# A change to a kernel

A Trainium2 kernel in Tile. Each change is traced through the code before it is run; then its result is given, and at the end why.

## The inputs

From the reference program:

~~~python
D_MODEL = 1024
BATCH = 1
SEQ = 256
DEPTH = 2
GRID_W = 64
CTX_LEN = 256
MIX_HALF = D_MODEL // 2
RET_HEADS = 4
RET_DV = MIX_HALF // RET_HEADS
RET_DK = RET_DV // 2
RET_DECAY_BASE = 5
GLA_HEADS = 4
GLA_DV = MIX_HALF // GLA_HEADS
GLA_DK = GLA_DV // 2
GLA_GATE_RANK = 16
GLA_GATE_TAU = 16.0
SCAN_CHUNK = 64
RET_QK = RET_HEADS * RET_DK
RET_V = RET_HEADS * RET_DV
GLA_QK = GLA_HEADS * GLA_DK
GLA_V = GLA_HEADS * GLA_DV
EVEN_SPLITS = (RET_QK, RET_QK, RET_V, RET_V, GLA_QK, GLA_QK, GLA_V, GLA_V, 2 * GLA_GATE_RANK)
EVEN_PROJ = 2 * RET_QK + 2 * RET_V + 2 * GLA_QK + 2 * GLA_V + 2 * GLA_GATE_RANK
ATT_HEAD_DIM = 64
ATT_Q_HEADS = D_MODEL // ATT_HEAD_DIM
ATT_GROUP = 4
ATT_KV_HEADS = ATT_Q_HEADS // ATT_GROUP
WINDOW = 128
ATT_BLOCK = 128
ATT_QW = ATT_Q_HEADS * ATT_HEAD_DIM
ATT_KVW = ATT_KV_HEADS * ATT_HEAD_DIM
ATT_PROJ = ATT_QW + 2 * ATT_KVW
ROPE_BASE = 10000.0
D_FF = 4 * D_MODEL
DEEPNORM_ALPHA = (2.0 * DEPTH) ** 0.25
LN_EPS = 1e-5
RMS_EPS = 1e-6
def setup_inputs(seed=0):
    out = dict(first_inputs(seed))
    for name, value in second_inputs(seed + 1).items():
        if name != "x":
            out[name + "_2"] = value
    return out
def setup_inputs(seed=0):
    import zlib
    import numpy as np
    out = dict(_drawn_inputs(seed))
    spreads = {}
    factors = {'ev_gla_gk_b': 8.0,
     'ev_gla_norm_g': 8.0,
     'od_sink': 8.0,
     'norm1_g_2': 4.004,
     'norm2_g_2': 7.382,
     'lb_logits_2': 7.178,
     'rec_out_g_2': 8.0,
     'q_norm_g_2': 8.0,
     'k_norm_g_2': 8.0,
     'idx_k_norm_g_2': 6.263,
     'idx_k_norm_b_2': 7.14,
     'attn_out_g_2': 8.0,
     'b_rg_2': 8.0,
     'b_re_2': 28.753}
    for name, (base, spread) in spreads.items():
        noise = np.random.default_rng([zlib.crc32(name.encode()), seed]).standard_normal(out[name].shape)
        drawn = base * np.exp(spread * noise) if base else spread * noise
        out[name] = __import__('jax').numpy.asarray(drawn.astype(out[name].dtype))
    for name, factor in factors.items():
        out[name] = (out[name] * factor).astype(out[name].dtype)
    return out
~~~

## The kernel

This version passes the check below. Parts that the changes do not touch are left out, as marked.

~~~python
import math
from contextlib import ExitStack
import numpy as np
import concourse.bass as bass
import concourse.tile as tile
from concourse import mybir
F32 = mybir.dt.float32
F32R = mybir.dt.float32r
BF = mybir.dt.bfloat16
I32 = mybir.dt.int32
AF = mybir.ActivationFunctionType
OP = mybir.AluOpType
AX = mybir.AxisListType
PS = bass.MemoryType.PSUM
DR = bass.MemoryType.DRAM
# ... lines 16 to 18 left out
def shape_constants():
# ... lines 20 to 58 left out
    for h in (64, 32, 16, 8, 4, 2, 1):
# ... lines 60 to 65 left out
        msk.append((base[:, None] == base[None, :]) & ~second[:, None] & second[None, :])
    msk.append(np.eye(128))
# ... lines 68 to 83 left out
    return {k: np.ascontiguousarray(v, dtype=f) for k, v in c.items()}
CONSTS = shape_constants()
COFF = {}
_o = 0
for _k, _v in CONSTS.items():
# ... lines 89 to 93 left out
def emit(tc, I, out, taps=None, stop=None):
# ... lines 95 to 97 left out
    def nm(p):
        cnt[0] += 1
        return f"{p}{cnt[0]}"
    pe, ve, ac, po, sy = nc.tensor, nc.vector, nc.scalar, nc.gpsimd, nc.sync
    cp = st.enter_context(tc.tile_pool(name="const", bufs=1))
    wr = st.enter_context(tc.tile_pool(name="wraw", bufs=5))
    wh = st.enter_context(tc.tile_pool(name="whi", bufs=4))
    wl = st.enter_context(tc.tile_pool(name="wlo", bufs=4))
    ps_st = st.enter_context(ExitStack())
    psum = {}
    def psum_tags(**tags):
        ps_st.pop_all().close()
        psum["pool"] = ps_st.enter_context(tc.tile_pool(name=nm("psum"), bufs=1, space=PS))
        psum["tags"] = tags
    def pst(tag, shape=(128, 512)):
        return psum["pool"].tile(list(shape), F32, name=nm(tag + "_"), tag=tag, bufs=psum["tags"][tag])
    dp = st.enter_context(tc.tile_pool(name="dram", bufs=1, space=DR))
    ap_ = st.enter_context(tc.tile_pool(name="act", bufs=1))
# ... lines 116 to 122 stand in the diff
        return ap_.tile(list(shape), dt, name=nm("e2_"), tag="e2", bufs=NB["e2"])
    def t1(dt=F32, shape=(128, 256)):
        return ap_.tile(list(shape), dt, name=nm("t1_"), tag="t1", bufs=NB["t1"])
    def t4(dt=F32, shape=(128, 1024)):
        return ap_.tile(list(shape), dt, name=nm("t4_"), tag="b4", bufs=NB["b4"])
    def sm(shape=(128, 16), dt=F32):
        return ap_.tile(list(shape), dt, name=nm("sm_"), tag="sm", bufs=NB["sm"])
# ... lines 130 to 134 left out
    CT = {}
    def cload(names, eng=None):
        for n in names:
            o, w = COFF[n]
            CT[n] = cp.tile([128, w], F32, name="c_" + n)
# ... lines 140 to 149 left out
    cload(["ident", "sel"])
    ident = CT["ident"]
    eps6 = cp.tile([128, 1], F32, name="eps6")
    eps5 = cp.tile([128, 1], F32, name="eps5")
    one = cp.tile([128, 1], F32, name="one")
# ... lines 155 to 157 left out
    mhalf = cp.tile([128, 8], F32, name="mhalf")
# ... lines 159 to 165 left out
    def act(o, i, fn, **k):
        return ac.activation(o, i, fn, **k)
    def split(src, hi, lo, heng=None, leng=None):
        if heng is ve:
            ve.tensor_copy(hi, src)
        else:
            act(hi, src, AF.Copy)
# ... lines 173 to 196 left out
    def h4(dt=F32R):
        return ap_.tile([128, 1024], dt, name=nm("h4_"), tag="b4", bufs=NB["b4"])
    class Opnd:
        def __init__(self, ntok, nk=8):
# ... lines 201 to 203 left out
            self.hi = [h4() for _ in range(g)]
            self.lo = [h4() for _ in range(g)]
# ... lines 206 to 218 left out
        pe.matmul(ps, ah, bh, start=start, stop=False)
        pe.matmul(ps, ah, bl, start=False, stop=False)
        pe.matmul(ps, al, bh, start=False, stop=stop)
    def gemm_f(w2d, c0, ncol, aT, ntok, evac, pairs=False):
        nm_ = ncol // 128
        ps = [mmps((128, ntok)) for _ in range(nm_)]
# ... lines 225 to 234 left out
    def mm_t(ps, aT, tsl, k, w, start, stop, cs=slice(None)):
# ... lines 236 to 239 left out
    def c128(c):
        return slice(c * 128, (c + 1) * 128)
    def gemm_t(w2d, c0, ncol, aT, toks, evac):
        ps = {t: mmps((128, ncol)) for t in toks}
        for half in range(2):
            w = wsplit(wload(kview(w2d, half * 4, 4, c0, ncol)))
            for t in toks:
                for k in range(4):
# ... lines 248 to 258 stand in the diff
    cT1 = cp.tile([128, 8, 32], F32, name="cT1")
    cT2 = cp.tile([128, 8, 32], F32, name="cT2")
    po.memset(cT1, 0.0)
# ... lines 262 to 265 left out
    bcol = cp.tile([128, 3, 48], F32, name="bcol")
    for i in range(3):
        br = t1()[:48, :128]
        bsrc = I["b_mod"][i:i + 1] if i < 2 else I["b_ada_2"]
        ac.dma_start(br, bsrc.rearrange("i (j p) -> (i j) p", p=128))
        ps = xps((128, 48))
        pe.transpose(ps, br, ident[:48, :48])
        ve.tensor_copy(bcol[:, i], ps)
    selr = cp.tile([128, 2, 128], F32, name="selr")
    for r in range(2):
        po.tensor_copy(selr[:, r], CT["sel"][:, r:r + 1].to_broadcast([128, 128]))
# ... lines 277 to 283 stand in the diff
        for half in range(2):
            v = wload(kview(w2d, half * 4, 4, blk * 512, 512))
            for k in range(4):
                pe.matmul(ps[32 * k:32 * k + 32, :], cT[:, half * 4 + k, :], v[:, k, :], start=half == 0,
                          stop=half == 1, skip_group_check=True, tile_position=(0, 32 * k))
        ev = t2()
        act(ev, ps, AF.Copy)
        return ev
    def mods_col(i, blk, ev):
        n = MOD[i][3]
        ps = xps((128, 4, 2))
        for j in range(4):
            pe.matmul(ps[:, j], ev[:, j * 128:(j + 1) * 128], CT["sel"][:, 0:2], start=True, stop=True,
                      skip_group_check=True)
        for r in range(n):
            ve.tensor_tensor(cfm[i][:, r, blk * 4:blk * 4 + 4], ps[:, :, r], bcol[:, i, blk * 4:blk * 4 + 4], op=OP.add)
    def mods_row(i, blk, ev, r, dst):
        b1d = MOD[i][1][blk * 512:(blk + 1) * 512]
        bb = t2()
        po.dma_start(bb, bass.AP(tensor=b1d.tensor, offset=b1d.offset, ap=[[0, 128], [1, 512]]))
# ... lines 304 to 315 stand in the diff
    for s, nme in enumerate(("x", "ctx")):
        for a in range(2):
            t_ = t4()
            ac.dma_start(t_, I[nme][0, a * 128:(a + 1) * 128, :])
            xin.append(t_)
    def affine_split(ps, dst, k, nk, c0, n, sc, bi):
# ... lines 322 to 325 left out
        hi, lo = dst.span(k, nk, c0, c0 + n)
        split(hv, hi, lo, heng=ve)
    def transpose_in(srcs, dst, c0, sc, bi, ks=range(0, 8, 2)):
        for k in ks:
            ps = xps((128, 2, 256))
            for j in range(2):
                for a in range(2):
                    pe.transpose(ps[:, j, a * 128:(a + 1) * 128], srcs[a][:, (k + j) * 128:(k + j + 1) * 128], ident)
            affine_split(ps, dst, k, 2, c0, 256, sc, bi)
    W = I["ev_w_in"][0]
    TOK = (0, 1, 2, 3)
    vb = {}
    s1 = cp.tile([128, 2, 8], F32, name="s1_0")
    hT = Opnd(512)
    vps = {t: mmps() for t in TOK}
    for half in range(2):
        mods(0, half)
        mods(0, 2 + half)
        for r in (1, 0):
            ve.tensor_scalar_add(s1[:, r, 4 * half:4 * half + 4], cfm[0][:, r, 8 + 4 * half:12 + 4 * half], 1.0)
            transpose_in(xin[2 * r:2 * r + 2], hT, 256 * r, s1[:, r], vec(0, 0, r), ks=(4 * half, 4 * half + 2))
        w = wsplit(wload(kview(W, half * 4, 4, 2048, 512)))
        for t in TOK:
            for k in range(4):
                mm_t(vps[t], hT, c128(t), half * 4 + k, w[k], half == 0 and k == 0, half == 1 and k == 3)
    for t in TOK:
# ... lines 352 to 354 left out
        act(vb[t], vps[t], AF.Copy)
# ... lines 356 to 359 left out
    th = cp.tile([128, 8], F32, name="th")
    ac.dma_start(th, bass.AP(tensor=I["ev_ret_theta"].tensor, offset=I["ev_ret_theta"].offset, ap=[[0, 128], [1, 8]]))
    lg = cp.tile([128, 8], F32, name="lg")
    ex, u, mk, num = sm((128, 8)), sm((128, 8)), sm((128, 8)), sm((128, 8))
# ... lines 364 to 366 left out
    ve.tensor_scalar(mk, u, 1.0, None, op0=OP.is_equal)
# ... lines 368 to 373 left out
    qa, ka, qb, kb, va = {}, {}, {}, {}, {}
    def ev_f(dst_q, dst_k, sq, sk):
        big = {}
        def f(m, ps):
            if m % 2 == 0:
                big[0] = t4()
            d = big[0][:, (m % 2) * 512:(m % 2) * 512 + 512]
            if m < 2:
                dst_q[m] = d
                act(d, ps, AF.Copy, scale=sq)
            else:
                dst_k[m - 2] = d
                act(d, ps, AF.Copy, scale=sk)
        return f
    def ev_t(dst):
        big = {}
        def f(t, ps):
            if t % 2 == 0:
                big[0] = t4()
            dst[t] = big[0][:, (t % 2) * 512:(t % 2) * 512 + 512]
            act(dst[t], ps, AF.Copy)
        return f
    gate_dram = dp.tile([2, 512, 512], F32, name="gates")
    def ev_gate(i):
        def f(t, ps):
            g = e2()
            act(g, ps, AF.Tanh, scale=0.5)
            ve.scalar_tensor_tensor(g, g, 1.0, ps, op0=OP.add, op1=OP.mult)
# ... lines 402 to 413 stand in the diff
        if grow is not None:
            po.tensor_tensor(g.rearrange("p (a b) -> p a b", a=4), g.rearrange("p (a b) -> p a b", a=4),
# ... lines 416 to 426 stand in the diff
    def av_ps(A_x, A_c, v, head):
        o = xps((128, 4, 128))
        hs = slice(head * 128, (head + 1) * 128)
        for t in range(4):
            terms = []
            if t < 2:
                for sb in range(2):
                    terms.append((A_x[:, sb, t * 128:(t + 1) * 128], v[sb][:, hs]))
            for sb in range(2):
                terms.append((A_c[sb][:, t * 128:(t + 1) * 128], v[2 + sb][:, hs]))
            for j, (a_, b_) in enumerate(terms):
# ... lines 438 to 441 left out
    lraw = t1(F32, (128, 8, 32))
    sy.dma_start(lraw, kview(W, 0, 8, 3072, 32))
    lrh = t1(F32R, (128, 8, 32))
    lrl = t1(F32R, (128, 8, 32))
    split(lraw, lrh, lrl)
    ps = xps()
    for k in range(8):
        mm3(ps[:32, :], lrh[:, k], lrl[:, k], hT[k][0], hT[k][1], k == 0, k == 7)
    act(lrT[:32, :], ps[:32, :], AF.Copy)
# ... lines 451 to 455 left out
    la = []
    for t in range(4):
# ... lines 458 to 462 left out
        ve.tensor_scalar(mn, zp, 0.0, None, op0=OP.min)
        ve.scalar_tensor_tensor(nab, mn, 2.0, zp, op0=OP.mult, op1=OP.subtract)
        act(nab, nab, AF.Exp)
        act(nab, nab, AF.Ln, bias=one)
# ... lines 467 to 478 stand in the diff
        for d in range(2):
            G = CT["gla_f" if d == 0 else "gla_b"]
            qI, kI = t2(), t2()
            qL, kL, qX, kX = t1(), t1(), t1(), t1()
# ... lines 483 to 485 left out
            for c in (2, 3, 0, 1):
                ps = xps()
                pe.matmul(ps[:, :384], la[c][:, d * 256 + blk * 128:d * 256 + blk * 128 + 128], G, start=True, stop=True)
                E = t2()
                act(E[:, :384], ps[:, :384], AF.Exp)
                act(E[:, 384:], ps[:, :128], AF.Exp, scale=-1.0)
                ve.tensor_mul(qI[:, c128(c)], q[:, c128(c)], E[:, 0:128])
                ve.tensor_mul(kI[:, c128(c)], k[:, c128(c)], E[:, 384:])
                Es[c] = E
            for s in range(2):
                cl, ce = 2 * s + later, 2 * s + early
                po.tensor_mul(qL[:, c128(s)], q[:, c128(cl)], Es[cl][:, 128:256])
                po.tensor_mul(kL[:, c128(s)], k[:, c128(ce)], Es[ce][:, 256:384])
            near, far = early, later
            po.tensor_mul(qX[:, c128(near)], q[:, c128(near)], Es[near][:, 128:256])
            ve.tensor_scalar(qX[:, c128(far)], qL[:, c128(0)], Es[near][:, 128 + el:129 + el], None, op0=OP.mult)
            po.tensor_mul(kX[:, c128(later)], k[:, c128(2 + later)], Es[2 + later][:, 256:384])
            ve.tensor_scalar(kX[:, c128(early)], kL[:, c128(1)], Es[2 + later][:, 128 + el:129 + el], None, op0=OP.mult)
            V.append((qI, kI, qL, kL, qX, kX))
        for hd in range(2):
            head = 2 * blk + hd
# ... lines 507 to 513 left out
            for sb in range(2):
                m(pc[sb][:, 0:256], fkX[pr, c128(sb)], fqX[pr, :], True, False)
                m(pc[sb][:, 0:256], bkX[pr, c128(sb)], bqX[pr, :], False, True)
            for sb in range(2):
                for s in range(2):
                    tgt = pc[sb][:, 256:512] if s else px[:, sb, :]
                    c = 2 * s + sb
                    m(tgt[:, c128(sb)], fkI[pr, c128(c)], fqI[pr, c128(c)])
                    if sb == 0:
                        m(tgt[:, c128(1)], fkL[pr, c128(s)], fqL[pr, c128(s)])
                    else:
                        m(tgt[:, c128(0)], bkL[pr, c128(s)], bqL[pr, c128(s)])
                    m(pb[:, c, :], bkI[pr, c128(c)], bqI[pr, c128(c)])
            Ac = [t2(), t2()]
            Ax = t2((F32), (128, 2, 256))
            for sb in range(2):
                act(Ac[sb], pc[sb], AF.Copy)
            act(Ax, px, AF.Copy)
            for sb in range(2):
# ... lines 533 to 542 stand in the diff
        for hd in range(2):
            head = 2 * blk + hd
            pr = slice(64 * hd, 64 * hd + 64)
            lf, lb = lg[:, head:head + 1], lg[:, 4 + head:5 + head]
# ... lines 547 to 560 left out
            for sb in range(2):
                pc = xps()
                pe.matmul(pc, ka[blk][pr, 256 + 128 * sb:384 + 128 * sb], qa[blk][pr, :], start=True, stop=True)
                ve.tensor_mul(Ac[sb][:, :256], pc[:, :256], DX[:, sb, :])
                ve.tensor_mul(Ac[sb][:, 256:], pc[:, 256:], DI[:, sb, :])
            px = xps((128, 2, 256))
            for sb in range(2):
# ... lines 568 to 578 stand in the diff
    pe.transpose(ps, prow, ident[:64, :64])
    pcol = cp.tile([128, 2, 2, 2, 8], F32, name="pcol")
    ve.tensor_copy(pcol.rearrange("p g i j k -> p (g i j k)"), ps)
    def sc_bias(i, j, cs, cb, name, nrow=2):
        s_ = cp.tile([128, nrow, 8], F32, name=name + "s")
        b_ = cp.tile([128, nrow, 8], F32, name=name + "b")
        for r in range(nrow):
            ve.tensor_scalar_add(b_[:, r], cs[r], 1.0)
            ve.tensor_mul(s_[:, r], b_[:, r], pcol[:, 0, i, j])
# ... lines 588 to 601 stand in the diff
        (eng or po).dma_start(t_, bass.AP(tensor=src_ap.tensor, offset=src_ap.offset, ap=[[0, 128], [1, 1024]]))
        return t_
    def ln_stats(z, bs, hf):
        ve.bn_stats(bs[:, hf], z[:, hf * 512:(hf + 1) * 512])
    def ln_apply(z, bs):
        mv = sm((128, 4))
# ... lines 608 to 612 left out
    def keep_x(z, rows, dst):
        xn = t4()
        po.tensor_tensor(xn, z, rows[0], op=OP.mult)
        po.tensor_tensor(xn, xn, rows[1], op=OP.add)
        po.dma_start(dst, xn)
# ... lines 618 to 620 left out
        ve.tensor_mul(tmp, ps, gate[:, cs])
        ve.scalar_tensor_tensor(z[:, cs], z[:, cs], ALPHA, tmp, op0=OP.mult, op1=OP.add)
    HF = (slice(0, 512), slice(512, 1024))
# ... lines 624 to 629 stand in the diff
        z[t] = t4()
        po.dma_start(z[t], I["x" if t < 2 else "ctx"][0, (t % 2) * 128:(t % 2) * 128 + 128, :])
        bst[t] = sm((128, 2, 6))
    h2T = Opnd(512)
    ps = {t: mmps() for t in (2, 3, 0, 1)}
    for half in (1, 0):
        w = wsplit(wload(kview(Wo, half * 4, 4, 0, 512)))
        for t in (2, 3, 0, 1):
            for k in range(4):
                mm_t(ps[t], yT, c128(t), half * 4 + k, w[k], half == 1 and k == 0, half == 0 and k == 3)
    for t in (2, 3, 0, 1):
        resid_half(ps[t], z[t], g1[t // 2], HF[0], e2())
        ln_stats(z[t], bst[t], 0)
    w = {}
    for half in (1, 0):
        for k, x_ in enumerate(wsplit(wload(kview(Wo, half * 4, 4, 512, 512)))):
            w[half * 4 + k] = x_
    for r in (1, 0):
        for t in (2 * r, 2 * r + 1):
            ps = mmps()
            for j, k in enumerate((4, 5, 6, 7, 0, 1, 2, 3)):
                mm_t(ps, yT, c128(t), k, w[k], j == 0, j == 7)
            resid_half(ps, z[t], g1[r], HF[1], e2())
# ... lines 653 to 657 left out
    for k in range(8):
        tap(f"h2h{k}", h2T[k][0].bitcast(F32))
        tap(f"h2l{k}", h2T[k][1].bitcast(F32))
# ... lines 661 to 680 stand in the diff
    def hidden(ps, hid, j, n):
        r, s = e2()[:, :n], e2()[:, :n]
        act(r, ps, AF.Relu)
# ... lines 684 to 695 left out
    def w2_mm(w, hid, t):
        ps = mmps()
        for k in range(4):
            mm_t(ps, hid, c128(t), k, w[k], k == 0, k == 3)
# ... lines 700 to 702 left out
    ps = [mmps() for _ in range(4)]
# ... lines 704 to 708 left out
    for c in range(1, 9):
        if c < 8:
            hids.append(Opnd(512, nk=4))
        pw = []
        for u in range(2):
# ... lines 714 to 721 left out
            if c == 8:
                pw.append(w)
                continue
            for t in range(4):
# ... lines 726 to 728 left out
                if c == 1:
                    act(acc[t][:, HF[u]], ps, AF.Copy)
                else:
                    ve.tensor_add(acc[t][:, HF[u]], ps, acc[t][:, HF[u]])
# ... lines 733 to 738 stand in the diff
                    xr = t2()
                    po.dma_start(xr, tok_rows(xcres if r else xres, t % 2)[:, cs])
                    po.tensor_tensor(acc[t][:, cs], acc[t][:, cs], g2[r][:, cs], op=OP.mult)
                    ve.scalar_tensor_tensor(acc[t][:, cs], xr, ALPHA, acc[t][:, cs], op0=OP.mult, op1=OP.add)
    while fills:
        fill()
    s1_1, b1_1 = sc_bias(0, 1, [vec(1, 1, r) for r in range(2)], [vec(1, 0, r) for r in range(2)], "ln01")
    xres1 = dp.tile([256, 1024], F32, name="xres1")
    hT = Opnd(512)
    for r in (1, 0):
        for t in (2 * r, 2 * r + 1):
            bs = sm((128, 2, 6))
            for hf in range(2):
                ps = w2_mm(pw[hf], hids[7], t)
                tmp = e2()
                ve.tensor_mul(tmp, ps, g2[r][:, HF[hf]])
# ... lines 755 to 757 left out
        transpose_in([acc[2 * r], acc[2 * r + 1]], hT, 256 * r, s1_1[:, r], b1_1[:, r])
    for a in range(2):
        keep_x(acc[a], lnr, tok_rows(xres1, a))
    for k in range(8):
        tap(f"hh{k}", hT[k][0].bitcast(F32))
        tap(f"hl{k}", hT[k][1].bitcast(F32))
# ... lines 764 to 766 left out
    identb = cp.tile([128, 128], BF, name="identb")
    ve.tensor_copy(identb, ident)
    cload_into(t4(), ["cosk", "sink", "perm", "wm"])
    wmb = cp.tile([128, 2, 128], BF, name="wmb")
    ve.tensor_copy(wmb.rearrange("p a b -> p (a b)"), CT["wm"])
    sinkr = cp.tile([128, 16], F32, name="sinkr")
    po.dma_start(sinkr, bass.AP(tensor=I["od_sink"].tensor, offset=I["od_sink"].offset, ap=[[0, 128], [1, 16]]))
    nsink = cp.tile([128, 16], F32, name="nsink")
# ... lines 775 to 777 left out
    W = I["od_w_qkv"][0]
    def rope(raw, dst):
        ps = xps((128, 256))
        pe.matmul(ps, CT["perm"], raw, start=True, stop=True)
        tmp = t1()
        ve.tensor_mul(tmp, ps, CT["sink"])
        po.tensor_mul(dst, raw, CT["cosk"])
        ve.tensor_add(dst, dst, tmp)
# ... lines 786 to 813 left out
        def ev_q(m, ps, cb=cb):
# ... lines 815 to 896 left out
    W = I["od_w_out"][0]
    def od_out(cb, half):
        r = wr.tile([128, 2048], F32, name=nm("wr_"), tag="wr")
        v = r.rearrange("p (k f) -> p k f", k=4)
        for a in range(2):
            sy.dma_start(v[64 * a:64 * a + 64], bass.AP(
                tensor=W.tensor, offset=W.offset + (half * 512 + a * 256) * 1024 + cb * 512,
                ap=[[1024, 64], [64 * 1024, 4], [1, 512]]))
        return v
    g1 = brow1024(mods_dram[1][0, 2048:3072])
    lnr = [brow1024(I["ln_g"][1, 0]), brow1024(I["ln_b"][1, 0])]
    s2, b2 = sc_bias(1, 0, [vec(1, 4, 0)], [vec(1, 3, 0)], "ln10", nrow=1)
    z, bst = {}, {}
    for t in range(2):
        z[t] = t4()
        po.dma_start(z[t], tok_rows(xres1, t))
        bst[t] = sm((128, 2, 6))
    h2T = Opnd(256)
    xres2 = dp.tile([256, 1024], F32, name="xres2")
    for cb in range(2):
        w = sum([wsplit(od_out(cb, half)) for half in range(2)], [])
        for t in range(2):
            ps = mmps()
            for k in range(8):
                mm_t(ps, aT, c128(t), k, w[k], k == 0, k == 7)
            resid_half(ps, z[t], g1, HF[cb], e2())
            ln_stats(z[t], bst[t], cb)
            if cb == 1:
                tap(f"z1_{t}", z[t])
# ... lines 926 to 932 left out
    for c in range(9):
        pw = []
        for u in range(2):
# ... lines 936 to 943 left out
            if c:
                pw.append(wsplit(wload(kview(W2, (c - 1) * 4, 4, u * 512, 512))))
                if c == 8:
                    continue
                for t in range(2):
                    for k in range(4):
                        mm_t(accp[t, u], hids[c - 1], c128(t), k, pw[u][k], c == 1 and k == 0, False)
    for t in range(2):
# ... lines 952 to 958 stand in the diff
    pe.transpose(ps, n_row, ident[:16, :16])
    ncol = cp.tile([128, 16], F32, name="ncol")
    ve.tensor_copy(ncol, ps)
    sB1 = cp.tile([128, 8], F32, name="sB1")
    sB2 = cp.tile([128, 8], F32, name="sB2")
# ... lines 964 to 966 left out
    g2 = brow1024(mods_dram[1][0, 5120:6144])
    lnr = [brow1024(I["ln_g"][1, 1]), brow1024(I["ln_b"][1, 1])]
    x2 = []
    xs = []
    def rms_rows(x, sq_to):
        ss = sm((128, 1))
        act(sq_to, x, AF.Square, accum_out=ss)
        rsqrt(ss, ss, 1e-6, 1.0 / 1024)
        return ss
    for a in range(2):
# ... lines 977 to 979 left out
        bs = sm((128, 2, 6))
        for hf in range(2):
            resid_half(accp[a, hf], zz, g2, HF[hf], e2())
# ... lines 983 to 986 left out
        x2.append(zz)
        w_ = t4()
        ss = rms_rows(zz, w_)
        ve.tensor_scalar(w_, zz, ss, None, op0=OP.mult)
        xs.append(w_)
    tap("x2", x2[0])
# ... lines 993 to 997 left out
    W = I["w_in_2"][0]
# ... lines 999 to 1008 left out
    sy.dma_start(kraw_, kview(W, 0, 8, 4096, 72))
# ... lines 1010 to 1012 left out
    ps = xps((72, 256))
    for k in range(8):
        mm3(ps, ikh[:, k], ikl[:, k], hB[k][0], hB[k][1], k == 0, k == 7)
    ikw = t1(F32, (72, 256))
    act(ikw, ps, AF.Copy)
    colp = cp.tile([128, 8], F32, name="colp")
    for nme, cc in (("q_norm_g_2", 0), ("k_norm_g_2", 1), ("idx_k_norm_g_2", 2), ("idx_k_norm_b_2", 3)):
# ... lines 1020 to 1026 stand in the diff
    pe.transpose(ps, orow, ident[:8, :8])
    ocol = cp.tile([128, 8], F32, name="ocol")
    ve.tensor_copy(ocol, ps)
    ikT = t1()
    iws = []
    for t in range(2):
        ps = xps((128, 72))
        pe.transpose(ps, ikw[:, t * 128:(t + 1) * 128], ident[:72, :72])
        iw = sm((128, 8))
        act(iw, ps[:, 64:72], AF.Copy, scale=8.0 ** -0.5)
        iws.append(iw)
        bs, mv = sm((128, 6)), sm((128, 2))
# ... lines 1039 to 1041 left out
        n_ = t1()[:, :128]
# ... lines 1043 to 1045 left out
        pe.transpose(ps2, n_, ident)
        act(ikT[:, t * 128:(t + 1) * 128], ps2, AF.Identity, scale=colp[:, 2:3], bias=colp[:, 3:4])
    iqT = t4()
    gemm_f(W, 3584, 512, hB, 256,
           lambda m, ps: act(iqT[:, m * 256:(m + 1) * 256], ps, AF.Copy, scale=0.125))
    M = []
    for tq in range(2):
        nk = 128 * (tq + 1)
        sc = t1()[:, :nk]
        work = t1()[:, :nk]
        per = 512 // nk
        groups = [[2 * (j + i) + o for j in range(per)] for i in range(0, 4, per) for o in range(2)]
        for gi, grp in enumerate(groups):
            ps = xps((128, per, nk))
            for j, hh in enumerate(grp):
# ... lines 1061 to 1065 left out
            for j, hh in enumerate(grp):
                first = admt[:, 0:128] if tq == 0 else admt[:, 128:384]
                ve.scalar_tensor_tensor(sc, r[:, j], iws[tq][:, hh:hh + 1], first if gi == 0 and j == 0 else sc,
                                        op0=OP.mult, op1=OP.add)
        tap(f"score{tq}", sc)
        src = sc
        for rnd in range(8):
            m8 = sm((128, 8))
# ... lines 1074 to 1084 left out
    ve.tensor_tensor(mxl, lbr[0], lbr[1], op=OP.max)
# ... lines 1086 to 1106 left out
        ps = xps((128, 4, 128))
# ... lines 1108 to 1119 left out
    def ev_qk(dst, cc):
        def f(t, ps):
            sq = t2()
            act(sq, ps, AF.Square)
            ss = sm((128, 8))
            ve.tensor_reduce(ss, sq.rearrange("p (h d) -> p h d", h=8), axis=AX.X, op=OP.add)
            rsqrt(ss, ss, 1e-6, 1.0 / 64)
            n_ = t2()
            ve.tensor_tensor(n_.rearrange("p (h d) -> p h d", h=8), ps.rearrange("p (h d) -> p h d", h=8),
                             ss[:, :, None].to_broadcast([128, 8, 64]), op=OP.mult)
            p2 = xps((128, 4, 128))
            for m in range(4):
                pe.transpose(p2[:, m], n_[:, m * 128:(m + 1) * 128], ident)
            act(dst.rearrange("p (m n) -> p m n", m=4)[:, :, t * 128:(t + 1) * 128], p2, AF.Copy,
                scale=colp[:, cc:cc + 1])
# ... lines 1135 to 1146 left out
        ps = xps((128, 4, 128))
# ... lines 1148 to 1155 left out
    for h in range(4):
        Es = []
        for t in range(2):
            E = t4()
            ev = E.rearrange("p (l n) -> p l n", l=8)
# ... lines 1161 to 1203 left out
    for t in range(2):
        sq = t2()
        act(sq, o2[t].rearrange("p a b -> p (a b)"), AF.Square)
        ss = sm((128, 4))
# ... lines 1208 to 1219 left out
    ps = xps((8, 384))
# ... lines 1221 to 1230 left out
    for tq in range(2):
# ... lines 1232 to 1234 left out
        for hh in range(8):
            pr = slice(64 * (hh % 2), 64 * (hh % 2) + 64)
            blk = hh // 2
# ... lines 1238 to 1257 left out
        at = t2()
# ... lines 1259 to 1262 left out
        sq = t2()
        act(sq, at, AF.Square)
        ss = sm((128, 8))
        ve.tensor_reduce(ss, sq.rearrange("p (h d) -> p h d", h=8), axis=AX.X, op=OP.add)
        rsqrt(ss, ss, 1e-6, 1.0 / 64)
        ve.tensor_tensor(at.rearrange("p (h d) -> p h d", h=8), at.rearrange("p (h d) -> p h d", h=8),
                         ss[:, :, None].to_broadcast([128, 8, 64]), op=OP.mult)
        out_T(at, 4, tq)
    W = I["w_out_2"][0]
    g1 = brow1024(mods_dram[2][0, 2048:3072])
    x3, h2r = [None] * 2, []
    for cb in range(2):
        ps = {t: mmps() for t in range(2)}
        cs = slice(cb * 512, (cb + 1) * 512)
        for half in range(2):
            w = wsplit(wload(kview(W, half * 4, 4, cb * 512, 512)))
            for t in range(2):
                for k in range(4):
                    mm_t(ps[t], mixT, c128(t), half * 4 + k, w[k], half == 0 and k == 0, half == 1 and k == 3)
        for t in range(2):
            tmp = t2()
            ve.tensor_mul(tmp, ps[t], g1[:, cs])
            ve.tensor_add(x2[t][:, cs], x2[t][:, cs], tmp)
    x3 = x2
    tap("x3", x3[0])
# ... lines 1288 to 1291 left out
    for t in range(2):
        w_ = t4()
        ss = rms_rows(x3[t], w_)
        ve.tensor_scalar(w_, x3[t], ss, None, op0=OP.mult)
        xs.append(w_)
    hm = [t4() for _ in range(2)]
    for k in range(0, 8, 2):
        ps = xps((128, 2, 256))
        for j in range(2):
            for a in range(2):
                pe.transpose(ps[:, j, a * 128:(a + 1) * 128], xs[a][:, (k + j) * 128:(k + j + 1) * 128], ident)
# ... lines 1303 to 1307 left out
    rws = [brow1024(mods_dram[2][0, 4096:5120]), brow1024(mods_dram[2][0, 3072:4096]), brow1024(I["norm2_g_2"][0])]
    po.tensor_scalar(rws[0], rws[0], 1.0, None, op0=OP.add)
    po.tensor_mul(rws[0], rws[0], rws[2])
    xhl = []
    xs_dram = dp.tile([256, 1024], F32, name="xs_dram")
    for t in range(2):
        po.tensor_mul(xs[t], xs[t], rws[0])
        ve.tensor_add(xs[t], xs[t], rws[1])
        po.dma_start(xs_dram[t * 128:(t + 1) * 128, :], xs[t])
# ... lines 1317 to 1323 stand in the diff
    ac.dma_start(brt[:, 0:4], bass.AP(tensor=I["b_rg_2"].tensor, offset=I["b_rg_2"].offset, ap=[[0, 128], [1, 4]]))
    ac.dma_start(brt[:, 4:20], bass.AP(tensor=I["b_re_2"].tensor, offset=I["b_re_2"].offset, ap=[[0, 128], [1, 16]]))
    ps = xps((20, 256))
    for k in range(8):
        pe.matmul(ps, wg[:, k], hmk[k], start=k == 0, stop=k == 7)
    lgT = t1(F32, (20, 256))
    act(lgT, ps, AF.Copy)
# ... lines 1331 to 1337 stand in the diff
        nonlocal off
        n = int(np.prod(shape))
        v = R_[:, off:off + n]
# ... lines 1341 to 1354 left out
        ve.tensor_reduce(mx, src, axis=AX.X, op=OP.max)
        ve.tensor_tensor(oh, src, mx.to_broadcast([128, 2, 4]), op=OP.is_equal)
        ve.tensor_tensor(oh, oh, tie, op=OP.mult)
        ve.tensor_reduce(tm2, oh, axis=AX.X, op=OP.max)
        ve.tensor_tensor(oh, oh, tm2.to_broadcast([128, 2, 4]), op=OP.is_equal)
# ... lines 1360 to 1362 left out
    ve.tensor_tensor(eg, gl, gm.to_broadcast([128, 2, 4]), op=OP.subtract)
    act(eg, eg, AF.Exp)
    ve.tensor_reduce(gate, eg, axis=AX.X, op=OP.add)
# ... lines 1366 to 1368 left out
    ve.tensor_reduce(ein, em, axis=AX.X, op=OP.add)
    oh1, oh2, m1, m2, e2 = rv("oh1", 2, 4), rv("oh2", 2, 4), rv("m1", 2, 1), rv("m2", 2, 1), rv("e2", 2, 4)
    first_max(ein, oh1, m1)
    ve.scalar_tensor_tensor(e2, oh1, -3.0e38, ein, op0=OP.mult, op1=OP.add)
    first_max(e2, oh2, m2)
    ew, w1_, w2_, comb = rv("ew", 2, 1), rv("w1", 2, 1), rv("w2", 2, 1), rv("comb", 2, 4)
    ve.tensor_tensor(ew, m2, m1, op=OP.subtract)
    act(ew, ew, AF.Exp)
    ve.scalar_tensor_tensor(w1_, ew, 1.0, gate, op0=OP.add, op1=OP.mult)
    ve.reciprocal(w1_, w1_)
    ve.tensor_tensor(w2_, w1_, ew, op=OP.mult)
# ... lines 1380 to 1386 stand in the diff
    pe.matmul(ps[:, 1], CT["lt"], g_oh[:, 1], start=True, stop=False, skip_group_check=True)
    pe.matmul(ps[:, 1], ones, g_oh[:, 0], start=False, stop=True, skip_group_check=True)
    pe.matmul(ps[:, 2], ones, g_oh[:, 0], start=True, stop=False, skip_group_check=True)
    pe.matmul(ps[:, 2], ones, g_oh[:, 1], start=False, stop=True, skip_group_check=True)
    rk4, rank = rv("rk4", 2, 4), rv("rank", 2, 1)
    ve.tensor_tensor(rk4, ps[:, 0:2], g_oh, op=OP.mult)
    ve.tensor_reduce(rank, rk4, axis=AX.X, op=OP.add)
# ... lines 1394 to 1398 left out
    ovi = cp.tile([128, 2], I32, name="ovi")
# ... lines 1400 to 1403 left out
    for t in range(2):
        for g in range(4):
            ve.tensor_scalar(Gv[:, t, g], CT["slot"], rank[:, t], g_oh[:, t, g:g + 1], op0=OP.is_equal, op1=OP.mult)
        act(Gr[:, t * 512:(t + 1) * 512], Gf[:, t * 512:(t + 1) * 512], AF.Copy)
    GT = h4()
    for t in range(2):
        ps = xps((128, 4, 128))
        for g in range(4):
            pe.transpose(ps[:, g], Gv[:, t, g], ident)
        act(GT[:, t * 512:(t + 1) * 512], ps.rearrange("p a b -> p (a b)"), AF.Copy)
    cbs = cp.tile([128, 4, 4], F32, name="cbs")
    ps = xps((128, 4, 4))
# ... lines 1416 to 1420 left out
    for k in range(8):
        for part in range(2):
# ... lines 1423 to 1425 left out
            if part == 0:
                act(xg[k][0], ps, AF.Copy)
            else:
                ve.tensor_copy(xg[k][1], ps)
    acc = [t4() for _ in range(2)]
    def experts(steps):
# ... lines 1432 to 1448 left out
        def down(step, hh, hl_):
            wsrc, _, _, _, gts, e, first = step
# ... lines 1451 to 1480 left out
        for step in steps:
            wsrc, xop, sl, cb, _, e, _ = step
# ... lines 1483 to 1498 left out
    with tc.If(ovn > 0):
# ... lines 1500 to 1502 left out
        o_, _ = COFF["slot"]
# ... lines 1504 to 1510 left out
        ps = xps((128, 256))
# ... lines 1512 to 1515 left out
        ps = xps((128, 4))
# ... lines 1517 to 1539 left out
    g2 = brow1024(mods_dram[2][0, 5120:6144])
# ... lines 1541 to 1547 left out
def kernel(**inputs):
# ... lines 1549 to 1551 left out
    arrays, I = {}, {}
    data = dict(inputs)
    data["consts"] = const_array()
    for name, a in data.items():
        a = np.ascontiguousarray(a)
        arrays[name + "_in"] = a
        I[name] = nc.dram_tensor(name + "_in", a.shape, mybir.dt.from_np(a.dtype), kind="ExternalInput").ap()
# ... lines 1559 to 1563 left out
~~~

## The check

Each version is built for the chip and then run in the instruction-level simulator with its race detector on. The run must end, and the outputs must be finite and agree with the reference within bounds. A version can fail by a data race, a semaphore race, a deadlock, NaN or inf, wrong values, a read of memory that it has not written, or a refusal by the build. The simulator fills memory that was never written with NaN and refuses most reads of bytes that still belong to an earlier tile. Tile gives a tile its slot at its first write; tiles of one tag take their slots in the order in which the code first writes them, while other ready work may be reordered; a deadlock over slots is found when the kernel is built.

## Change 1, to the kernel above

~~~diff
--- before.py
+++ after.py
@@ -116,7 +116,7 @@
     def tap(name, ap):
         if taps and name in taps:
             sy.dma_start(taps[name], ap)
-    NB = {"t2": 9, "e2": 3, "b4": 22, "t1": 8, "sm": 24}
+    NB = {"t2": 8, "ro": 4, "e2": 3, "b4": 21, "t1": 8, "sm": 24}
     def t2(dt=F32, shape=(128, 512)):
         return ap_.tile(list(shape), dt, name=nm("t2_"), tag="t2", bufs=NB["t2"])
     def e2(dt=F32, shape=(128, 512)):
@@ -248,11 +248,11 @@
                     mm_t(ps[t], aT, c128(t), half * 4 + k, w[k], half == 0 and k == 0, half == 1 and k == 3)
                 if half == 1:
                     evac(t, ps[t])
-    crow = cp.tile([24, 128], F32, name="crow")
+    crow = t1()[:24, :128]
     ac.dma_start(crow[0:8], I["c"].rearrange("b (k p) -> (b k) p", p=128))
     ac.dma_start(crow[8:16], I["c_ctx"].rearrange("(k p) -> k p", p=128))
     ac.dma_start(crow[16:24], I["c_2"].rearrange("b (k p) -> (b k) p", p=128))
-    csil = cp.tile([24, 128], F32, name="csil")
+    csil = t1()[:24, :128]
     act(csil, crow, AF.Silu)
     cps = xps((128, 24))
     pe.transpose(cps, csil, ident[:24, :24])
@@ -277,7 +277,7 @@
     MOD = [(I["w_mod"][0], I["b_mod"][0], cT1, 2), (I["w_mod"][1], I["b_mod"][1], cT1, 2),
            (I["w_ada_2"][0], I["b_ada_2"][0], cT2, 1)]
     cfm = [cp.tile([128, n, 48], F32, name=f"cfm{i}") for i, (_, _, _, n) in enumerate(MOD)]
-    mods_dram = [dp.tile([1, 6144], F32, name=f"mods{i}") for i in range(3)]
+    mods_dram = [dp.tile([n, 6144], F32, name=f"mods{i}") for i, n in enumerate((2, 1, 1))]
     def mods_ev(i, blk):
         w2d, _, cT, _ = MOD[i]
         ps = xps()
@@ -304,12 +304,16 @@
         ps = xps()
         pe.matmul(ps, selr[:, r], ev, start=True, stop=True)
         ve.tensor_add(dst, ps, bb)
-    def mods(i, blk, rows=None, col=True):
+    def mods(i, blk):
+        mods_col(i, blk, mods_ev(i, blk))
+    def mods_rows(i, blk, col=False):
         ev = mods_ev(i, blk)
         if col:
             mods_col(i, blk, ev)
-        for r, dst in (rows or {}).items():
-            mods_row(i, blk, ev, r, dst[:, (blk % 2) * 512:(blk % 2) * 512 + 512])
+        for r in range(2 if i == 0 else 1):
+            o = t2()
+            mods_row(i, blk, ev, r, o)
+            po.dma_start(mods_dram[i][r:r + 1, blk * 512:(blk + 1) * 512], o[0:1, :])
     def vec(i, v, r):
         return cfm[i][:, r, v * 8:v * 8 + 8]
     xin = []
@@ -402,12 +406,16 @@
             po.dma_start(gate_dram[i, t * 128:(t + 1) * 128, :], g)
         return f
     yT = Opnd(512)
-    def rms_gate(head, o_ps, gi, gcol, grow, kchunk):
+    def rms_head(o_ps):
+        o = ap_.tile([128, 512], F32, name=nm("ro_"), tag="ro", bufs=NB["ro"])
+        act(o, o_ps.rearrange("p a b -> p (a b)"), AF.Copy)
         sq = t2()
-        act(sq, o_ps.rearrange("p a b -> p (a b)"), AF.Square)
+        po.tensor_tensor(sq, o, o, op=OP.mult)
         ss = sm((128, 4))
         ve.tensor_reduce(ss, sq.rearrange("p (a b) -> p a b", a=4), axis=AX.X, op=OP.add)
         rsqrt(ss, ss, 4e-6, 4.0 / 128)
+        return o, ss
+    def gate_head(o, ss, gi, gcol, grow, kchunk):
         g = t2()
         sy.dma_start(g.rearrange("p (a b) -> p a b", a=4),
                      gate_dram[gi, :, gcol:gcol + 128].rearrange("(a p) f -> p a f", p=128))
@@ -416,11 +424,10 @@
                              grow[:, None, :].to_broadcast([128, 4, 128]), op=OP.mult)
         y = t2()
         for a in range(4):
-            ve.scalar_tensor_tensor(y[:, a * 128:(a + 1) * 128], o_ps[:, a, :], ss[:, a:a + 1],
-                                    g[:, a * 128:(a + 1) * 128], op0=OP.mult, op1=OP.mult)
+            ve.scalar_tensor_tensor(y[:, c128(a)], o[:, c128(a)], ss[:, a:a + 1], g[:, c128(a)], op0=OP.mult, op1=OP.mult)
         ps = xps()
         for a in range(4):
-            pe.transpose(ps[:, a * 128:(a + 1) * 128], y[:, a * 128:(a + 1) * 128], ident)
+            pe.transpose(ps[:, c128(a)], y[:, c128(a)], ident)
         hi, lo = yT[kchunk]
         act(hi, ps, AF.Copy)
         ve.tensor_sub(lo, ps, hi.bitcast(F32))
@@ -467,12 +474,12 @@
         po.tensor_sub(mn, mn, nab)
         la.append(mn)
     gemm_f(W, 1536, 512, hT, 512, ev_f(qb, kb, 0.125, 1.0))
-    gemm_t(W, 2560, 512, hT, TOK, ev_gate(1))
-    tap("qb", qb[0])
-    tap("la", la[0])
+    mods_rows(0, 4)
+    mods_rows(0, 5)
     ngr = cp.tile([128, 128], F32, name="ngr")
     ac.dma_start(ngr, bass.AP(tensor=I["ev_gla_norm_g"].tensor, offset=I["ev_gla_norm_g"].offset,
                               ap=[[0, 128], [1, 128]]))
+    heads = []
     for blk in range(2):
         q, k = qb[blk], kb[blk]
         V = []
@@ -533,10 +540,19 @@
                 ve.copy_predicated(Ax[:, sb, c128(sb)], CT["below"].bitcast(I32), pb[:, sb, :])
                 ve.copy_predicated(Ac[sb][:, 256 + 128 * sb:384 + 128 * sb], CT["below"].bitcast(I32), pb[:, 2 + sb, :])
             o = av_ps(Ax, Ac, vb, head)
-            rms_gate(head, o, 1, head * 128, ngr, 4 + head)
+            heads.append(rms_head(o))
+    gemm_t(W, 2560, 512, hT, TOK, ev_gate(1))
+    for h_, (o, ss) in enumerate(heads):
+        gate_head(o, ss, 1, h_ * 128, ngr, 4 + h_)
+    for blk in (6, 8):
+        mods(0, blk)
     gemm_f(W, 0, 512, hT, 512, ev_f(qa, ka, 1.0, 0.125))
+    for blk in (7, 9):
+        mods(0, blk)
     gemm_t(W, 512, 512, hT, TOK, ev_t(va))
-    gemm_t(W, 1024, 512, hT, TOK, ev_gate(0))
+    mods_rows(0, 10)
+    mods_rows(0, 11)
+    heads = []
     cload_into(t4(), ["rdp", "rdm"])
     cload_into(t4(), ["rxf", "rxb"])
     for blk in range(2):
@@ -568,11 +584,14 @@
                 pe.matmul(px[:, sb, :], ka[blk][pr, 128 * sb:128 * sb + 128], qa[blk][pr, :256], start=True, stop=True)
             ve.tensor_mul(Ax, px, DI)
             o = av_ps(Ax, Ac, va, head)
-            rms_gate(head, o, 0, head * 128, None, head)
+            heads.append(rms_head(o))
+    gemm_t(W, 1024, 512, hT, TOK, ev_gate(0))
+    for h_, (o, ss) in enumerate(heads):
+        gate_head(o, ss, 0, h_ * 128, None, h_)
     for k in range(8):
         tap(f"yT{k}", yT[k][0].bitcast(F32))
         tap(f"yL{k}", yT[k][1].bitcast(F32))
-    prow = cp.tile([64, 128], F32, name="prow")
+    prow = t1()[:64, :128]
     ac.dma_start(prow[0:32], I["ln_g"].rearrange("i j (k p) -> (i j k) p", p=128))
     ac.dma_start(prow[32:64], I["ln_b"].rearrange("i j (k p) -> (i j k) p", p=128))
     ps = xps((128, 64))
@@ -588,14 +607,6 @@
             ve.tensor_mul(b_[:, r], b_[:, r], pcol[:, 1, i, j])
             ve.tensor_add(b_[:, r], b_[:, r], cb[r])
         return s_, b_
-    g1 = [t4() for _ in range(2)]
-    g2 = [t4() for _ in range(2)]
-    for blk in (4, 5):
-        mods(0, blk, rows={0: g1[0], 1: g1[1]}, col=False)
-    for blk in (6, 7, 8, 9):
-        mods(0, blk)
-    for blk in (10, 11):
-        mods(0, blk, rows={0: g2[0], 1: g2[1]}, col=False)
     s2, b2 = sc_bias(0, 0, [vec(0, 4, r) for r in range(2)], [vec(0, 3, r) for r in range(2)], "ln00")
     def brow1024(src_ap, eng=None):
         t_ = t4()
@@ -624,6 +635,7 @@
     xcres = dp.tile([256, 1024], F32, name="xcres")
     xres = dp.tile([256, 1024], F32, name="xres")
     Wo = I["ev_w_out"][0]
+    g1 = [brow1024(mods_dram[0][r, 2048:3072]) for r in range(2)]
     lnr = [brow1024(I["ln_g"][0, 0]), brow1024(I["ln_b"][0, 0])]
     z, bst = {}, {}
     for t in (2, 3, 0, 1):
@@ -661,20 +673,12 @@
     if stop == "l0a":
         st.close()
         return
-    def row_out(i, blk, col=False):
-        def f():
-            ev = mods_ev(i, blk)
-            if col:
-                mods_col(i, blk, ev)
-            o = t2()
-            mods_row(i, blk, ev, 0, o)
-            po.dma_start(mods_dram[i][0:1, blk * 512:(blk + 1) * 512], o[0:1, :])
-        return f
     fills = [lambda b=b: mods(1, b) for b in (0, 2, 1, 3, 6, 8, 7, 9)]
-    fills += [row_out(1, b) for b in (4, 5, 10, 11)]
+    fills += [lambda b=b: mods_rows(1, b) for b in (4, 5, 10, 11)]
     fills += [lambda b=b: mods(2, b) for b in (0, 2, 1, 3)]
-    fills += [row_out(2, b) for b in (4, 5)] + [row_out(2, b, True) for b in (6, 8, 7, 9)]
-    fills += [row_out(2, b) for b in (10, 11)]
+    fills += [lambda b=b: mods_rows(2, b) for b in (4, 5)]
+    fills += [lambda b=b: mods_rows(2, b, True) for b in (6, 8, 7, 9)]
+    fills += [lambda b=b: mods_rows(2, b) for b in (10, 11)]
     def fill():
         if fills:
             fills.pop(0)()
@@ -733,6 +737,7 @@
             fill()
         if c == 7:
             lnr = [brow1024(I["ln_g"][0, 1]), brow1024(I["ln_b"][0, 1])]
+            g2 = [brow1024(mods_dram[0][r, 5120:6144]) for r in range(2)]
             for t in (2, 3, 0, 1):
                 r = t // 2
                 for cs in HF:
@@ -952,7 +957,7 @@
         for hf in range(2):
             for k in range(4):
                 mm_t(accp[t, hf], hids[7], c128(t), k, pw[hf][k], False, k == 3)
-    n_row = cp.tile([16, 128], F32, name="n_row")
+    n_row = t1()[:16, :128]
     ac.dma_start(n_row[0:8], I["norm1_g_2"].rearrange("i (k p) -> (i k) p", p=128))
     ac.dma_start(n_row[8:16], I["norm2_g_2"].rearrange("i (k p) -> (i k) p", p=128))
     ps = xps((128, 16))
@@ -1020,7 +1025,7 @@
         for a in range(2):
             ac.dma_start(colp[64 * a:64 * a + 64, cc:cc + 1], I[nme].rearrange("i p -> p i"))
     ve.tensor_scalar(colp[:, 0:1], colp[:, 0:1], 0.125, None, op0=OP.mult)
-    orow = cp.tile([8, 128], F32, name="orow")
+    orow = t1()[:8, :128]
     ac.dma_start(orow[0:4], I["rec_out_g_2"].rearrange("i (k p) -> (i k) p", p=128))
     ac.dma_start(orow[4:8], I["attn_out_g_2"].rearrange("i (k p) -> (i k) p", p=128))
     ps = xps((128, 8))
@@ -1317,7 +1322,7 @@
         hi, lo = h4(), h4()
         split(xs[t], hi, lo)
         xhl.append((hi, lo))
-    wg = cp.tile([128, 8, 20], F32, name="wg")
+    wg = t1(F32, (128, 8, 20))
     ac.dma_start(wg[:, :, 0:4], I["w_rg_2"][0].rearrange("(k p) f -> p k f", p=128))
     ac.dma_start(wg[:, :, 4:20], I["w_re_2"][0].rearrange("(k p) f -> p k f", p=128))
     brt = cp.tile([128, 20], F32, name="brt")
@@ -1331,7 +1336,7 @@
     ps = xps((128, 2, 20))
     for t in range(2):
         pe.transpose(ps[:, t], lgT[:, t * 128:(t + 1) * 128], ident[:20, :20])
-    R_ = cp.tile([128, 400], F32, name="route")
+    R_ = t2(F32, (128, 400))
     rt = {}
     off = 0
     def rv(name, *shape):
@@ -1380,7 +1385,7 @@
     ve.tensor_tensor(comb, oh1, w1_.to_broadcast([128, 2, 4]), op=OP.mult)
     ve.tensor_tensor(oh2, oh2, w2_.to_broadcast([128, 2, 4]), op=OP.mult)
     ve.tensor_tensor(comb, comb, oh2, op=OP.add)
-    ones = cp.tile([128, 128], F32, name="ones")
+    ones = t1()[:, :128]
     po.memset(ones, 1.0)
     ps = xps((128, 3, 4))
     pe.matmul(ps[:, 0], CT["lt"], g_oh[:, 0], start=True, stop=True, skip_group_check=True)
~~~

### Trace

**Step 1. Hunks in order.**
1. `NB`: t2 9→8, b4 22→21, new tag `ro` with 4 slots.
2. `crow`, `csil`: from `cp` to t1 slots.
3. `mods_dram[0]` grows to [2, 6144].
4. `mods` loses `rows`; new `mods_rows` writes rows to DRAM.
5. `rms_gate` becomes `rms_head` (ro, t2, sm) and `gate_head` (t2, PSUM, yT).
6. GLA: `mods_rows(0, 4)` and `(0, 5)` come first; gate gemm and `gate_head` follow the heads; `mods` 6 to 9 are spread out.
7. Retention: the same shape; `prow` becomes t1.
8. The old `g1`/`g2` block goes; `g1` is reloaded before Wo, `g2` at `c == 7`.
9. `row_out` becomes `mods_rows` in `fills`.
10. `n_row`, `orow`, `wg`, `ones` become t1; `R_` becomes t2.

**Step 2. Space.** Per partition, ro adds 4 × 2048 = 8192, t2 gives back 2048 and b4 gives back 4096: +2048. The constants removed are six of 512 bytes, `wg` 640 and `R_` 1600: 5312. The net is −3264, so there is no new pressure on SBUF.

**Step 3. t1 slots.** `t1` is defined above `crow`. `crow` is written by three DMAs on rows 0:8, 8:16 and 16:24, all of what `act(csil, crow, AF.Silu)` reads; `csil` dies at the transpose. `prow`, `n_row` and `orow` have the same shape and die at one transpose each. `wg` is 8·20·4 = 640 bytes, within the 1024-byte slot, and both column ranges 0:4 and 4:20 are loaded before the router matmul. GLA keeps 4 t1 tiles per direction, 8 in all, exactly the tag; no new t1 tile lives across it, as `crow` is dead and `prow` comes later.

**Step 4. Does t2 with 8 slots hold GLA?** For d=0: `qI, kI` plus four `E` make 6. The E tiles are read by the qL/kL/qX/kX lines of their own d, so they are dead when d=1 needs room. For d=1: two old, two new, four E = 8, exactly the tag. In the head loop: four from V, `Ac` two, `Ax` one = 7; `av_ps` ends the last three before `sq`, giving 5. `ev`, `bb` and `o` of `mods_rows` are finished before GLA by instructions that need nothing later. With 9 slots, at most one unseen persistent t2 tile could have existed; lines 483-485 and 507-513 are left out, and no printed line shows one. The printed count fits with no spare.

**Step 5. ro and sm.** Each head takes one ro slot, so the fourth head fills the tag. The gate gemm uses mm PSUM, e2 and weights, none of which waits on ro. `gate_head` then reads `o` for the last time. Retention's first `rms_head` comes after all four GLA `gate_head` calls in code, so its slot depends only on earlier code. Four `ss` of 24 sm slots stay held meanwhile.

**Step 6. PSUM.** `gemm_t` opens four mm tiles after GLA, and after retention. Would the pool have too few there? In the earlier code `gemm_f(W, 0, ...)`, also four mm tiles, followed the GLA loop directly, so the same pool served both. After retention no printed `psum_tags` stands between the loop and the new gemm. `o_ps` is now released after one copy, where it used to be held through the gating, so xps pressure falls.

**Step 7. Operands of rms_head and gate_head.** `po.tensor_tensor(sq, o, o, op=OP.mult)` reads the SBUF copy, not PSUM; the Trainium skill's PSUM page bars GpSimd from PSUM, and this obeys. `o[:, c128(a)]`, `ss` and `g` all start at partition 0. The square is the same fp32 quantity as before.

**Step 8. Gates through DRAM.** `ev_gate(1)` stores every t to `gate_dram[1]` before `gate_head` loads it; slot 0 likewise. hT must stay intact: it is rebound only after FFN 1, and `W` only at `od_w_qkv`. Both late gemms read the right operands. yT chunks 4+h_ and then h_ cover 0 to 7.

**Step 9. b4 with 21.** In retention hT (8) now stays live, with four yT tiles from GLA (yT takes slots only at first write), qa/ka 2, va 2 and constants 2: 18. The other four yT tiles come when hT is dead. In the FFN: h2T 8, acc 4, two hids of 4 = 20; formerly g2 made it 22. So the drop to 21 is paid for by loading `g2` late. At `c == 7` h2T has served its last W1 gemm, so lnr 2 and g2 2 find room. Later: hT 8, acc 4, hids[7] 4, lnr 2, g2 2 = 20. Wo, before `h2T` is first written: yT 8, g1 2, lnr 2, z 4 = 16, two below the earlier count.

**Step 10. Who writes the g1/g2 rows?** `mods_rows(0, 4)` and `(0, 5)` store columns 2048:3072 of rows 0 and 1; `(0, 10)` and `(0, 11)` store 5120:6144. `selr[:, r]` holds both rows. `brow1024(mods_dram[0][r, 2048:3072])` starts at 2048 for r=0 and 6144+2048 = 8192 for r=1, with 1024 elements in step 1, which stays in the row. Is the raw `bass.AP` ordered behind the stores? It names the DRAM tile's own tensor and offset, and Tile tracks RAW dependencies through tile access history; the mods 1 and 2 rows travel this path too. g2's first use is the `po.tensor_tensor(acc..., g2[r]...)` after its load.

**Step 11. cfm.** `s2, b2` read vec 3 (columns 24 to 31, blocks 6 and 7) and vec 4 (32 to 39, blocks 8 and 9). All four `mods(0, blk)` calls precede it. Blocks 4, 5, 10 and 11 skip columns, and printed readers of vec 2 or 5 use the rows instead. For i=1 and 2 `range(1)` writes row 0 only, and `fills` keeps its order, with `True` for 6, 8, 7, 9 of i=2.

**Step 12. R_ and ones.** `R_` holds one t2 slot through routing, leaving 7 for the experts, whose bodies (lines 1432 to 1539) are left out. `R_` is written view by view as before, and 1600 bytes fit in 2048. `ones` is set whole by `memset` before its matmuls. Whether the hidden expert code keeps eight t2 tiles live cannot be seen; nor can b4 peaks in the second and third layers.

**Step 13. Weighing.** No printed line gives a fault. The riskiest new access is `g1`/`g2` through DRAM, closed by the earlier `po.dma_start(mods_dram[i][r:r+1, ...])` stores and Tile's tracking. The remaining risk is a slot deadlock in unseen code with t2 at 8 (7 beside `R_`) or b4 at 21. The forecast is a pass.

Verdict before the run: it passes the check (chance of passing: 76 in 100).

### Result

The version passed the check.

## Why change 1 passed

A near version deadlocked:

~~~text
DeadlockException: Deadlock detected!
Tile t1_156_776 (needed by I-810, InstTensorTensor from kernel.py::507) is waiting for a slot of tag 't1' of pool 'act' (bufs=6); all of that tag's slots are held by t1_140_732, t1_141_733, t1_142_734, t1_143_735, t1_154_774, t1_155_775.
Tile wr_296_1475 (needed by I-1476, InstDMACopy from kernel.py::178) is waiting for a slot of tag 'wr' of pool 'wraw' (bufs=5); all of that tag's slots are held by wr_269_1299, wr_270_1305, wr_274_1321, wr_275_1327, wr_295_1469.
If the tiles on a line above must be live at the same time, raise bufs= for their tag or give some of them another tag.
  line 1565, in kernel: with tile.TileContext(nc) as tc:
~~~

From that version to this one (the hunks that bear on the fault; 7 others are left out):

~~~diff
--- before.py
+++ after.py
@@ -117,5 +117,5 @@
         if taps and name in taps:
             sy.dma_start(taps[name], ap)
-    NB = {"t2": 8, "ro": 4, "e2": 3, "b4": 21, "t1": 6, "sm": 24}
+    NB = {"t2": 8, "ro": 4, "e2": 3, "b4": 21, "t1": 8, "sm": 24}
     def t2(dt=F32, shape=(128, 512)):
         return ap_.tile(list(shape), dt, name=nm("t2_"), tag="t2", bufs=NB["t2"])
~~~

The t1 tag in GLA is one of the printed counts with no spare, as t2 is too. Each direction runs `qL, kL, qX, kX = t1(), t1(), t1(), t1()`, and `V.append((qI, kI, qL, kL, qX, kX))` keeps all four. The head matmuls, such as `m(pc[sb][:, 0:256], bkX[pr, c128(sb)], bqX[pr, :], False, True)`, come only after both directions. So 8 tiles live together, and `"t1": 8` holds them with none spare.

The near version set `"t1": 6`. Its message lists t1_140 to t1_143, likely the first direction's four, and t1_154 and t1_155, likely `qL` and `kL` of the second. t1_156, wanted by I-810, is then likely `qX`, first written by `po.tensor_mul(qX[:, c128(near)], ...)`. Matmuls that read the second direction's tiles must run before any of the first four is free, so nothing moves. The rule, that all slots of a tag held means waiting, comes from the message. The `wr` line is likely a result: later weight loads stall behind the blocked GLA work.

The kernel before the change also had 8. The new t1 users fit because they die early or start late: `crow` ends at the Silu and `csil` at the transpose after it, and `prow`, `n_row`, `orow`, `wg` and `ones` come after GLA. The near deadlock was found in the build, so it gives no program.

The trace in hindsight. The forecast was right. Step 3 decided it: "GLA keeps 4 t1 tiles per direction, 8 in all, exactly the tag", which the near message bears out at 6 slots. Step 13 put the main risk at the DRAM rows and at t2 and b4, and did not name t1 as the tight tag.

Recounted: 5312 bytes of constants freed, net −3264; t2 peaks at 8 on printed lines; FFN b4 is 20.

Steps 4, 9 and 12 rested on left-out lines: the tag of the `la` tiles, the first write of `h2T` in the Wo phase, and the expert bodies. The pass settles that t2 at 8 and b4 at 21 suffice and, in the simulator, that the `mods_dram` reads are ordered; a chip run is not run.

To carry over. When constants move into a rotating tag or its slot count is cut, count the tiles of that tag that a later loop keeps alive together across iterations, and check that the new users are dead before it or start after it, or that the tag has slots left for them beside the loop's own.
